# A change to a kernel

A Trainium2 kernel in raw Bass. Each change is traced through the code before it is run; then its result is given, and at the end why.

## The inputs

From the reference program:

~~~python
D_MODEL = 1024
BATCH = 1
SEQ = 256
DEPTH = 2
DEC_BATCH = 8
DEC_SEQ = 4
PAST_LEN = 1024
PAGE_SIZE = 128
N_MIXERS = 2
N_RET_LAYERS = (DEPTH + 1) // 2
N_MOBA_LAYERS = DEPTH // 2
RET_HEADS = 4
RET_DK = 256
RET_DV = 512
RET_CHUNK = 128
RET_QK = RET_HEADS * RET_DK
RET_V = RET_HEADS * RET_DV
MOBA_HEADS = 8
MOBA_DH = 128
MOBA_W = MOBA_HEADS * MOBA_DH
MOBA_BLOCK = 256
MOBA_TOPK = 3
MOBA_QBLK = 16
EPS = 1e-6
NEG = -1e30
kernel_name = "retnet_moba_hybrid_step"
_drawn_inputs = setup_inputs
def setup_inputs(seed: int = 0) -> dict:
    key = jax.random.key(seed)
    ks = jax.random.split(key, 20)
    n_pages = PAST_LEN // PAGE_SIZE
    used = DEC_BATCH * n_pages
    n_pool = used + max(1, used // 4)
    f32 = jnp.float32
    D = D_MODEL
    nrm = lambda k, shape, s: jax.random.normal(k, shape, f32) * s
    page_table = jax.random.permutation(ks[0], n_pool)[:used].reshape(DEC_BATCH, n_pages).astype(jnp.int32)
    return {
        "x_prompt": nrm(ks[1], (BATCH, SEQ, D), 1.0),
        "x_sample": nrm(ks[2], (DEC_BATCH, DEC_SEQ, D), 1.0),
        "c_prompt": nrm(ks[3], (BATCH, D), 1.0),
        "c_sample": nrm(ks[4], (DEC_BATCH, D), 1.0),
        "state_ret": nrm(ks[5], (N_RET_LAYERS, DEC_BATCH, RET_HEADS, RET_DK, RET_DV), 0.1),
        "cache_k": nrm(ks[6], (N_MOBA_LAYERS, n_pool, PAGE_SIZE, MOBA_HEADS, MOBA_DH), 1.0),
        "cache_v": nrm(ks[7], (N_MOBA_LAYERS, n_pool, PAGE_SIZE, MOBA_HEADS, MOBA_DH), 1.0),
        "page_table": page_table,
        "norm_g": 1.0 + nrm(ks[8], (DEPTH, D), 0.02),
        "w_ada": nrm(ks[9], (DEPTH, D, 3 * D), 0.5 * D ** -0.5),
        "b_ada": nrm(ks[10], (DEPTH, 3 * D), 0.02),
        "w_ret_in": nrm(ks[11], (N_RET_LAYERS, D, 2 * RET_QK + 2 * RET_V), D ** -0.5),
        "ret_gn_g": 1.0 + nrm(ks[12], (N_RET_LAYERS, RET_HEADS, RET_DV), 0.02),
        "w_ret_out": nrm(ks[13], (N_RET_LAYERS, RET_V, D), RET_V ** -0.5),
        "w_moba_in": nrm(ks[14], (N_MOBA_LAYERS, D, 4 * MOBA_W), D ** -0.5),
        "moba_q_g": 1.0 + nrm(ks[15], (N_MOBA_LAYERS, MOBA_DH), 0.02),
        "moba_k_g": 1.0 + nrm(ks[16], (N_MOBA_LAYERS, MOBA_DH), 0.02),
        "w_moba_out": nrm(ks[17], (N_MOBA_LAYERS, MOBA_W, D), MOBA_W ** -0.5),
    }
def setup_inputs(seed=0):
    import zlib
    import numpy as np
    out = dict(_drawn_inputs(seed))
    spreads = {}
    factors = {}
    for name, (base, spread) in spreads.items():
        noise = np.random.default_rng([zlib.crc32(name.encode()), seed]).standard_normal(out[name].shape)
        drawn = base * np.exp(spread * noise) if base else spread * noise
        out[name] = __import__('jax').numpy.asarray(drawn.astype(out[name].dtype))
    for name, factor in factors.items():
        out[name] = (out[name] * factor).astype(out[name].dtype)
    return out
~~~

## The kernel

This version passes the check below. Parts that the changes do not touch are left out, as marked.

~~~python
from contextlib import ExitStack
import numpy as np
import concourse.bass as bass
from concourse import mybir
F32 = mybir.dt.float32
F32R = mybir.dt.float32r
I32 = mybir.dt.int32
ALU = mybir.AluOpType
ACT = mybir.ActivationFunctionType
AX_X = mybir.AxisListType.X
P = 128
D = 1024
KT = D // P
CH = 512
NP = 256
NS = 8
TS = 4
ROWS = NP + NS * TS
RH, DK, DV = 4, 256, 512
MH, DH = 8, 128
PAGES = 8
PAST = PAGES * P
EPS = 1e-6
NEG = -1e30
RING = 4
ADA_FIRST, ADA_GATE = (2, 3, 0, 1), (4, 5)
RET_VT = RH * DV // P
# ... lines 28 to 34 stand in the diff
    for name, n in CONSTS:
        out[name] = (at, n)
        at += n
    return out, at
def const_table():
    where, width = const_columns()
    t = np.zeros((P, width), np.float64)
    p = np.arange(P)
    def put(name, a):
        at, n = where[name]
        t[:, at:at + n] = np.asarray(a, np.float64).reshape(P, n)
    put("ident", np.eye(P))
    put("rep", (p[:, None] % 32) == (p[None, :] % 32))
    put("pick_prompt", np.repeat((p % 32 == 0)[:, None], P, 1))
    put("pick_seq", (p[:, None] % 32) == 1 + (p[None, :] % 32) // TS)
    put("pick_den", (p[:, None] // 32 == p[None, :] // 32) & (p[:, None] % 4 == p[None, :] % 4)
        & ((p[:, None] % 8) // 4 == (p[None, :] % 8) // 4))
    gamma = 1.0 - 2.0 ** (-5.0 - np.arange(RH))
    i = np.arange(P)
    put("dec_p", (gamma[None, :, None] ** -(i[:, None, None] + 1.0)) * (i[None, None, :] >= i[:, None, None]))
    r = np.arange(32)
    same = (p[:, None] < 32) & (p[:, None] // TS == r[None, :] // TS) & (r[None, :] % TS >= p[:, None] % TS)
# ... lines 57 to 62 stand in the diff
    put("tie", np.repeat(np.array([[1, 2, 3, 4]]), P, 0))
    put("hmask", ((p[:, None] % 32) < 8) & ((p[:, None] % 32) // 4 == np.arange(2)[None, :]))
    put("eps", np.full((P, 1), EPS))
    dist = np.full((P, 3 * P), 1e33)
    d0 = p[:, None] - p[None, :]
    dist[:, 0:P] = np.where(d0 >= 0, d0, 1e33)
    d1 = P + p[:, None] - np.arange(2 * P)[None, :]
    dist[:, P:3 * P] = np.where(d1 >= 0, d1, 1e33)
    put("dist_p", dist)
    g, ii, h2, q = p // 32, (p % 32) // 8, (p % 8) // 4, p % 4
    slope = 2.0 ** (-8.0 * (2 * g + h2 + 1.0) / MH)
    kpos = (np.arange(PAGES)[:, None] * P + np.arange(32)[None, :]).reshape(-1)
    put("alibi", -slope[:, None] * (PAST + q[:, None] - kpos[None, :] - 32 * ii[:, None]))
# ... lines 76 to 78 left out
    put("alibi_new", np.where(ok, -slope[:, None, None] * (q[:, None, None] - key[None, None, :] % TS), NEG))
    return t.astype(np.float32)
ADA_AT = {RH - 1: [(0, c) for c in ADA_GATE]}
G_AFTER = 3
SPLIT = [("ret", h, b) for h in range(RH) for b in range(3)] + [("moba", c, 0) for c in range(6)]
LOW_BY = {u: "vector" if u[0] == "ret" and u[2] else "gpsimd" for u in SPLIT}
LOW_LAG = 2
def stream_units():
    units = [("ada", 0, c) for c in ADA_FIRST]
    for h in range(RH):
# ... lines 89 to 109 left out
def bank_plan():
    plan, count, turn = {}, [0] * 8, {"pair": 0, "misc": 0}
# ... lines 112 to 114 left out
    def misc(label):
        use(label, 6 + turn["misc"] % 2)
        turn["misc"] += 1
# ... lines 118 to 130 left out
    def turn_h(layer):
        for n in range(3):
            misc(("hT", layer, n, 0))
            misc(("hT", layer, n, 1))
    misc(("cT", 0))
    misc(("cT", 1))
    ada(0, ADA_FIRST)
    turn_h(0)
    def new(h, s):
        misc(("new", h, s, 0))
        misc(("new", h, s, 1))
    for h in range(RH):
        use(("part", "ret", h, 0), 4)
        pair(("row", "ret", h, 0, 0), ("row", "ret", h, 0, 1))
        for s in range(NS if h else 0):
            new(h - 1, s)
        use(("row", "ret", h, 0, 2), 5)
        project(("ret", h, 1))
        if h:
            for n in range(3):
                misc(("yT", h - 1, n))
        for n in range(3):
            misc(("qkT", h, n))
        project(("ret", h, 2))
# ... lines 155 to 167 stand in the diff
        misc(("yT", RH - 1, n))
    project(("rout", 0))
    ada(1, ADA_FIRST[:3])
    project(("rout", 1))
    ada(1, ADA_FIRST[3:] + ADA_GATE)
    turn_h(1)
    def turn_rows(which):
        for n in range(2):
            misc(("pT", which, n, 0))
            misc(("pT", which, n, 1))
    for c in range(6):
        use(("part", "moba", c), 4)
        pair(("row", "moba", c, 0), ("row", "moba", c, 1))
# ... lines 181 to 224 left out
def build(nc, t):
# ... lines 226 to 234 left out
    with ExitStack() as ctx:
# ... lines 236 to 240 left out
        ring = sb("ring", [P, RING, KT * CH])
        consts = sb("consts", [P, cwidth])
        X = sb("x_rows", [P, 3, D])
        mod_at = -(-nc.sbuf_base // 32) * 32
        mod = sb("modulation", [P, 3, 2, D])
        hT_at = -(-nc.sbuf_base // 32) * 32
        hT = sb("h_turned", [P, KT, ROWS])
        norm_b = sb("norm_gain", [P, D])
        bias_ada = sb("ada_bias", [P, CH])
        cT = sb("c_turned", [P, KT, 32])
        part = sb("partial", [P, CH])
        stat = sb("stats", [P, 96])
        ptab = sb("pages", [1, NS * PAGES], I32)
# ... lines 254 to 260 stand in the diff
        size = max(sum(int(np.prod(shape)) for _, shape in spec) for spec in (spec0, spec1))
        arena_at = -(-nc.sbuf_base // 32) * 32
        arena = sb("arena", [P, size])
        def place(spec):
            at, out = 0, {}
            for name, shape in spec:
                n = int(np.prod(shape))
                v = arena[:, at:at + n]
                if len(shape) == 2:
                    v = v.rearrange("p (a b) -> p a b", a=shape[0])
                if len(shape) == 3:
                    v = v.rearrange("p (a b c) -> p a b c", a=shape[0], b=shape[1])
                out[name] = v
# ... lines 274 to 279 left out
        L0, _ = place(spec0)
        kM = rounded("keys_by_sequence", (NS, DK), in_arena(spec0, "kM"))
        kmix = rounded("key_parts", (DK,), in_arena(spec0, "kmix"))
        vmix = rounded("value_parts", (DV,), in_arena(spec0, "vmix"))
        h_high = rounded("h_high", (KT, ROWS), hT_at)
# ... lines 285 to 291 left out
        c_rows = L0["kM"].rearrange("p a b -> p (a b)")[:, 0:D]
# ... lines 293 to 298 left out
        py = [L1["py"], norm_b[:, 512:768].rearrange("p (a b) -> p a b", a=2)]
# ... lines 300 to 306 left out
        bank = [ctx.enter_context(nc.psum_tensor(f"bank{b}", [P, CH], F32)) for b in range(8)]
        def const(name, pattern=None, **kw):
            at, n = cols[name]
            v = consts[:, at:at + n]
            return v.rearrange(pattern, **kw) if pattern else v
        ident = const("ident")
        SUMSQ, ROOT, RSTD, MEANVAR, SD, RSD = 0, 3, 6, 10, 16, 19
# ... lines 314 to 316 left out
        PEN, BMAX, MAXB, BIAS, SUMS, DENS = 58, 62, 66, 68, 74, 80
# ... lines 318 to 330 left out
        kM_ready, gate_ready, sT_ready = (sem(n) for n in ("kM_ready", "gate_ready", "sT_ready"))
        state_new = sem("state_new")
        state_out = [sem(f"state_out{i}") for i in range(2 * RH)]
# ... lines 334 to 345 left out
        prompt_state_out, k_out, rows_out = sem("prompt_state_out"), sem("k_out"), sem("rows_out")
        def wait_full(eng, label):
            b, n = plan[label]
            eng.wait_ge(full[b], n + 1)
            return bank[b]
        def wait_read(eng, label):
            b, n = plan[label]
            eng.wait_ge(free[b], n + 1)
# ... lines 354 to 357 left out
        def sealed(ins, label):
            ins.then_inc(full[plan[label][0]], 1)
        def read_out(ins, label):
            ins.then_inc(free[plan[label][0]], 1)
# ... lines 362 to 379 left out
        def _(sp):
# ... lines 381 to 406 left out
            for n, (kind, a, b) in enumerate(units):
# ... lines 408 to 426 left out
                elif kind == "ret":
                    src = t["w_ret_in"][0].rearrange("(k p) n -> p k n", p=P)
                    if b == 0:
                        sp.dma_start(w[:, :, 0:DK], src[:, :, a * DK:(a + 1) * DK]).then_inc(got, 16)
                        at = RH * DK + a * DK
                        sp.dma_start(w[:, :, DK:2 * DK], src[:, :, at:at + DK]).then_inc(got, 16)
                    else:
                        at = 2 * RH * DK + (b - 1) * RH * DV + a * DV
                        sp.dma_start(w, src[:, :, at:at + DV]).then_inc(got, 16)
# ... lines 436 to 471 left out
        def _(pe):
            opened = [0] * 8
            def open_bank(label):
                b, n = plan[label]
                assert opened[b] == n, label
                opened[b] += 1
                if n:
                    pe.wait_ge(free[b], n)
                return bank[b]
            def add_groups(tag):
                label = ("row",) + tag + (2,)
                o = open_bank(label)
                wait_read(pe, ("part",) + tag)
                sealed(pe.matmul(o[:, :], const("rep"), part[:, :], start=True, stop=True), label)
            def project(tag, xT, tiles, between=None, before_half=None):
                outs, halves = {}, len(tiles)
                for half in range(halves):
# ... lines 489 to 492 left out
                    for n in (2, 0, 1):
                        label = ("part",) + tag if n == 2 else ("row",) + tag + (n,)
                        if half == 0:
                            outs[n] = open_bank(label)
                        o = outs[n]
                        for k in range(KT):
                            kk = half * KT + k
                            if n == 2:
                                g = 32 * (k % 4)
                                last = pe.matmul(o[g:g + 32, :], xT[:, kk, NP:ROWS], w[:, k, :],
                                                 start=kk < 4, stop=ends and k >= 4)
                            else:
                                if between and half == 0:
                                    between(KT * n + k)
                                last = pe.matmul(o[:, :], xT[:, kk, n * P:(n + 1) * P], w[:, k, :],
                                                 start=kk == 0, stop=ends and k == KT - 1)
                        if ends:
                            sealed(last, label)
                        elif n == 1:
                            last.then_inc(half_used, 1)
                add_groups(tag)
            def project_parts(tag, unit, between=None):
# ... lines 515 to 519 left out
                o = open_bank(("part",) + tag)
                for k in range(KT):
                    g = 32 * (k % 4)
                    last = pe.matmul(o[g:g + 32, :], hT[:, k, NP:ROWS], w[:, k, :], start=k < 4, stop=k >= 4)
                sealed(last, ("part",) + tag)
                o = [open_bank(("row",) + tag + (i,)) for i in range(2)]
                for k in range(KT + LOW_LAG):
# ... lines 527 to 535 left out
                    if k >= LOW_LAG:
                        kk = k - LOW_LAG
                        pe.wait_ge(low_ready[LOW_BY[unit]], KT * m + kk + 1)
                        for i in range(2):
                            last = pe.matmul(o[i][:, :], xs[0][i][:, kk, :], low[:, kk, :], start=False,
                                             stop=kk == KT - 1)
                            if kk == KT - 1:
                                sealed(last, ("row",) + tag + (i,))
                            elif i == 1 and kk % 2:
                                last.then_inc(high_used, 1)
                add_groups(tag)
            def ada(layer, chunks):
                for c in chunks:
                    label = ("part", "ada", layer, c)
                    w = wait_unit(pe, ("ada", layer, c)).rearrange("p (k n) -> p k n", k=KT)
                    o = open_bank(label)
# ... lines 552 to 554 left out
                    for k in range(KT):
                        g = 32 * (k % 4)
                        last = pe.matmul(o[g:g + 32, :], cT[:, k, :], w[:, k, :], start=0 < k < 4, stop=k >= 4)
                    sealed(last, label)
                    for n, pick in ((0, "pick_prompt"), (1, "pick_seq")):
                        o = open_bank(("mod", layer, c, n))
                        wait_read(pe, label)
                        sealed(pe.matmul(o[:, :], const(pick), part[:, :], start=True, stop=True),
                               ("mod", layer, c, n))
            def turn(label, srcs):
                o = open_bank(label)
                for i, src in enumerate(srcs):
                    last = pe.transpose(o[:, i * P:(i + 1) * P], src, ident)
                sealed(last, label)
# ... lines 569 to 577 left out
            def turn_y(h):
                for n in range(3):
                    pe.wait_ge(y_ready, 3 * h + n + 1)
                    turn(("yT", h, n), [L0["y"][:, n, k * P:(k + 1) * P] for k in range(4)])
# ... lines 582 to 591 left out
            q, k, kd, v, qkT = (L0[x] for x in ("q", "k", "kd", "v", "qkT"))
            def new(h, s, j):
# ... lines 594 to 596 left out
                o = open_bank(("new", h, s, j))
                sealed(pe.matmul(o[:, :], kM[:, s, j * P:(j + 1) * P], vmix[:, :], start=True, stop=True),
# ... lines 599 to 603 left out
            for h in range(RH):
                project_parts(("ret", h, 0), ("ret", h, 0), new_of_head_before if h else None)
                project_parts(("ret", h, 1), ("ret", h, 1))
                if h:
                    turn_y(h - 1)
                for n in range(3):
                    wait_read(pe, ("row", "ret", h, 0, n))
                    turn(("qkT", h, n), [q[:, n, 0:P], q[:, n, P:DK], k[:, n, 0:P], k[:, n, P:DK]])
                project_parts(("ret", h, 2), ("ret", h, 2))
                for layer, c in ADA_AT.get(h, ()):
                    ada(layer, (c,))
                o = open_bank(("scores", h))
                for n in range(3):
                    wait_read(pe, ("qkT", h, n))
                    m = P if n < 2 else 32
# ... lines 619 to 633 stand in the diff
                    old = state_slot(h, s)
                    for j in range(2):
                        n = 2 * s + j
                        g = 32 * (n % 4)
                        last = pe.matmul(o[g:g + 32, :], L0["qpad"][:, j, 32 * s:32 * s + 32], old[:, j, :],
                                         start=0 < n < 4, stop=n >= 12)
                sealed(last, ("part", "o", h))
                o = open_bank(("row", "o", h, 0))
# ... lines 642 to 656 stand in the diff
                    wait_read(pe, ("yT", RH - 1, n))
            assert (RH - 1) * DV >= D and 2 * NS == 2 * KT
            project(("rout", 0), L0["yT"], [("rout", 0, 0), ("rout", 0, 1)],
                    lambda i: new(RH - 1, i // 2, i % 2), last_head_turned)
            ada(1, ADA_FIRST[:3])
            project(("rout", 1), L0["yT"], [("rout", 1, 0), ("rout", 1, 1)])
            ada(1, ADA_FIRST[3:] + ADA_GATE)
            turn_h(1)
            def turn_rows(k):
                which = c - 4
                i = k - (3, 5)[which]
                if 0 <= i < 4:
                    pe.wait_ge(qk_rows, 6 * (which + 1))
# ... lines 670 to 682 left out
            def sample_scores(s):
                o = open_bank(("QK", s))
# ... lines 685 to 688 left out
                for e in range(2):
                    for j in range(4):
                        for g in range(4):
                            last = pe.matmul(o[32 * g:32 * g + 32, 0:288], qs[:, g, j, e, :], kt[:, 2 * g + e, j, :],
                                             start=e == 0 and j == 0, stop=e == 1 and j == 3)
                sealed(last, ("QK", s))
            def sample_values(s):
                pe.wait_ge(P_ready, s + 1)
                o = open_bank(("PT", s))
# ... lines 698 to 700 left out
                sealed(pe.matmul(o[:, 3 * P:3 * P + 5], const("pick_den"), st(SUMS, 5), start=True, stop=True,
                                 skip_group_check=True), ("PT", s))
                o = open_bank(("PV", s))
                wait_read(pe, ("PT", s))
                for half in range(2):
                    vv = wait_unit(pe, ("v", s, half)).rearrange("p (i n) -> p i n", i=4)
                    for i in range(4):
                        for g in range(4):
                            last = pe.matmul(o[32 * g:32 * g + 8, 0:2 * DH], pts[:, half, g, i, :],
                                             vv[:, i, 2 * g * DH:2 * (g + 1) * DH], start=half == 0 and i == 0,
                                             stop=False)
                    if half == 0:
                        last.then_inc(v_half_used, 1)
                for g in range(4):
                    last = pe.matmul(o[32 * g:32 * g + 8, 0:2 * DH], pts[:, 2, g, 0, :],
                                     L1["v"][:, 2, 2 * g * DH:2 * (g + 1) * DH], start=False, stop=True)
                sealed(last, ("PV", s))
            def prompt_scores(h):
                o = open_bank(("pS", h))
                pe.matmul(o[:, 0:P], pqT[:, h, 0:P], pkT[:, h, 0:P], start=True, stop=True, skip_group_check=True)
                sealed(pe.matmul(o[:, P:3 * P], pqT[:, h, P:NP], pkT[:, h, :], start=True, stop=True,
                                 skip_group_check=True), ("pS", h))
            def prompt_values(h):
                pe.wait_ge(pP_ready, h + 1)
                turn(("pP", h), [L1["px"][:, j * P:(j + 1) * P] for j in range(3)])
                o = open_bank(("pO", h))
                wait_read(pe, ("pP", h))
                vh = [L1["v"][:, n, h * DH:(h + 1) * DH] for n in range(2)]
                pe.matmul(o[:, 0:DH], L1["pPT"][:, 0, :], vh[0], start=True, stop=True, skip_group_check=True)
                pe.matmul(o[:, DH:2 * DH], L1["pPT"][:, 1, :], vh[0], start=True, stop=False, skip_group_check=True)
                sealed(pe.matmul(o[:, DH:2 * DH], L1["pPT"][:, 2, :], vh[1], start=False, stop=True,
                                 skip_group_check=True), ("pO", h))
# ... lines 733 to 737 left out
            def prompt_tile(tag, xT, n):
                w = weights(tag)
                o = open_bank(("row",) + tag + (n,))
                for k in range(KT):
                    last = pe.matmul(o[:, :], xT[:, k, n * P:(n + 1) * P], w[:, k, :], start=k == 0, stop=k == KT - 1)
                sealed(last, ("row",) + tag + (n,))
            def sample_tile(tag):
                w = weights(tag)
                o = open_bank(("part",) + tag)
                for k in range(KT):
                    g = 32 * (k % 4)
                    last = pe.matmul(o[g:g + 32, :], hT[:, k, NP:ROWS], w[:, k, :], start=k < 4, stop=k >= 4)
                sealed(last, ("part",) + tag)
# ... lines 751 to 803 left out
        def _(act):
            readers = []
            def copy_part(tag):
# ... lines 807 to 809 left out
                read_out(nc.scalar.activation(part[:, :], o[:, :], ACT.Copy), ("part",) + tag)
                readers.append(("mod", tag[1], tag[2], 1) if tag[0] == "ada" else ("row",) + tag + (2,))
            def norm_rows(layer):
# ... lines 813 to 820 left out
                nc.scalar.activation(st(ROOT, 3), st(SUMSQ, 3), ACT.Sqrt, bias=const("eps"),
                                     scale=1.0 / D).then_inc(root, 1)
            def turned(dst, label, n):
                o = wait_full(act, label)
                m = P if n < 2 else 32
                read_out(nc.scalar.activation(dst[:, :, n * P:n * P + m],
                                              o[:, :].rearrange("p (k m) -> p k m", k=4)[:, :, 0:m], ACT.Copy), label)
            def high_weights(u, pairs):
                n, _ = split_at(u)
                w = wait_unit(act, u)
                for i in pairs:
# ... lines 832 to 837 left out
                    nc.scalar.activation(w_high[u[0] == "moba"][:, 2 * i:2 * i + 2, :].rearrange("p a b -> p (a b)"),
                                         w[:, 2 * i * CH:(2 * i + 2) * CH], ACT.Copy).then_inc(high_ready, 1)
            def turn_h(layer):
                for n in range(3):
                    for half in range(2):
# ... lines 843 to 846 left out
                        nc.scalar.activation(h_high[:, 4 * half:4 * half + 4, n * P:(n + 1) * P],
                                             o[:, :].rearrange("p (k m) -> p k m", k=4),
                                             ACT.Copy).then_inc(h_high_ready, 1)
            act.wait_ge(consts_in, 16)
            act.wait_ge(c_in, 32)
            nc.scalar.activation(c_rows, c_rows, ACT.Silu).then_inc(c_silu, 1)
            for c in ADA_FIRST:
                copy_part(("ada", 0, c))
                if c == ADA_FIRST[2]:
                    norm_rows(0)
            turn_h(0)
            act.wait_ge(h_ready, 3)
            high_weights(("ret", 0, 0), range(4))
            act.wait_ge(tables_in, 16)
            q, k, kd = L0["q"], L0["k"], L0["kd"]
            for h in range(RH):
                high_weights(("ret", h, 1), range(2))
# ... lines 864 to 870 stand in the diff
                    o = wait_full(act, label)
                    nc.scalar.activation(q[:, n, :], o[:, 0:DK], ACT.Copy,
# ... lines 873 to 879 stand in the diff
                    read_out(nc.scalar.activation(k[:, n, :], o[:, DK:2 * DK], ACT.Copy, scale=DK ** -0.5), label)
                high_weights(("ret", h, 2), range(2))
                copy_part(("ret", h, 1))
                high_weights(("ret", h, 2), range(2, 4))
                if h:
                    for n in range(3):
                        turned(L0["yT"][:, 4 * h - 4:4 * h, :], ("yT", h - 1, n), n)
                copy_part(("ret", h, 2))
                for n in range(3):
                    label = ("row", "ret", h, 2, n)
                    o = wait_full(act, label)
                    if h:
                        act.wait_ge(y_ready, 3 * (h - 1) + n + 1)
# ... lines 893 to 903 stand in the diff
                    nc.scalar.activation(st(SD + n), st(MEANVAR + 2 * n + 1), ACT.Sqrt,
                                         bias=const("eps")).then_inc(sd_ready, 1)
                    if h + 1 < RH:
                        high_weights(("ret", h + 1, 0), (n,) if n < 2 else (2, 3))
            for n in range(3):
                turned(L0["yT"][:, 4 * RH - 4:4 * RH, :], ("yT", RH - 1, n), n)
            copy_part(("rout", 0))
            for c in ADA_FIRST[:3]:
                copy_part(("ada", 1, c))
            copy_part(("rout", 1))
            norm_rows(1)
            copy_part(("ada", 1, ADA_FIRST[3]))
            copy_part(("ada", 1, ADA_GATE[0]))
            act.wait_ge(prompt_state_out, 16 * RH)
# ... lines 918 to 921 left out
            for c in range(6):
# ... lines 923 to 935 left out
                for n in range(3):
                    label = ("row", "moba", c, n)
                    done = 3 * c + n
                    if c < 4:
# ... lines 940 to 944 left out
                        nc.scalar.activation(st(MSD, 4), st(MS, 4), ACT.Sqrt, bias=const("eps"),
                                             scale=1.0 / DH).then_inc(msd_ready, 1)
# ... lines 947 to 961 left out
            def prompt_turned(h):
# ... lines 963 to 965 left out
                read_out(nc.scalar.activation(L1["pPT"].rearrange("p a b -> p (a b)"), o[:, 0:3 * P], ACT.Copy),
                         ("pP", h))
            def prompt_rows(h):
# ... lines 969 to 972 left out
                nc.scalar.activation(py[h % 2][:, 0, :], o[:, 0:DH], ACT.Copy, scale=st(PRS))
                read_out(nc.scalar.activation(py[h % 2][:, 1, :], o[:, DH:2 * DH], ACT.Copy, scale=st(PRS + 1)),
                         ("pO", h))
            def gate_values(c, tiles):
                act.wait_ge(h_joined, 2)
                for n in tiles:
# ... lines 979 to 982 left out
                    read_out(nc.scalar.activation(L1["G"][:, n, (c - 6) * CH:(c - 5) * CH], o[:, :], ACT.Silu), label)
            def head_turned(h):
                o = wait_full(act, ("pY", h))
                read_out(nc.scalar.activation(pyT[:, h, :], o[:, 0:NP], ACT.Copy), ("pY", h))
            def sequence_turned(s):
                o = wait_full(act, ("OT", s))
                read_out(nc.scalar.activation(
                    oT[:, :, TS * s:TS * s + TS].rearrange("p (g e) q -> p g e q", g=4),
                    o[:, 0:P].rearrange("p (g m) -> p g m", g=4)[:, :, 0:8].rearrange("p g (e q) -> p g e q", e=2),
                    ACT.Copy), ("OT", s))
# ... lines 993 to 997 left out
            for s in range(NS):
# ... lines 999 to 1010 left out
                for b in range(5):
# ... lines 1012 to 1016 left out
                    last = nc.scalar.activation(dst, src, ACT.Exp, bias=st(BIAS + b), accum_out=st(SUMS + b))
                last.then_inc(P_ready, 1)
# ... lines 1019 to 1021 left out
                nc.scalar.activation(L1["PTs"][:, 0:2, :].rearrange("p a b -> p (a b)"), o[:, 0:2 * P], ACT.Copy)
                nc.scalar.activation(st(DENS, 5), o[:, 3 * P:3 * P + 5], ACT.Copy, accum_out=st(DEN))
                read_out(nc.scalar.activation(L1["PTs"][0:32, 2, :], o[0:32, 2 * P:3 * P], ACT.Copy), ("PT", s))
# ... lines 1025 to 1028 left out
                if s == G_AFTER:
                    gate_values(7, range(3))
                    for half in range(2):
                        label = ("GT", half)
                        o = wait_full(act, label)
                        read_out(nc.scalar.activation(GT[:, 4 * half:4 * half + 4, :],
                                                      o[:, :].rearrange("p (k m) -> p k m", k=4)[:, :, 0:32],
                                                      ACT.Copy), label)
# ... lines 1037 to 1040 left out
        def _(pool):
# ... lines 1042 to 1044 left out
            pool.dma_start(L0["gn"], t["ret_gn_g"].rearrange("o h v -> o (h v)").partition_broadcast(P)
# ... lines 1046 to 1049 left out
            y, G = L0["y"], L0["G"]
# ... lines 1051 to 1053 left out
            for h in range(RH):
# ... lines 1055 to 1058 left out
                pool.wait_ge(k_parts, h + 1)
                nc.gpsimd.tensor_tensor(
                    kM[:, :, :], kmix[:, :].bitcast(F32).unsqueeze(1).broadcast_to([P, NS, DK]),
                    const("kmask_s").unsqueeze(2).broadcast_to([P, NS, DK]), ALU.mult).then_inc(kM_ready, 1)
                for n in range(3):
                    wait_read(pool, ("row", "ret", h, 2, n))
                    nc.gpsimd.tensor_tensor(G[:, n, :], G[:, n, :], L0["gn"][:, h * DV:(h + 1) * DV],
                                            ALU.mult).then_inc(gate_ready, 1)
                def gate_rows(n):
                    wait_read(pool, ("row", "o", h, n))
                    pool.wait_ge(gate_ready, 3 * h + n + 1)
                    nc.gpsimd.tensor_tensor(y[:, n, :], y[:, n, :], G[:, n, :], ALU.mult).then_inc(y_ready, 1)
                if h + 1 < RH:
# ... lines 1072 to 1078 stand in the diff
            pool.wait_ge(x_done, 3)
            pool.dma_start(gains[:, 0, :], t["moba_q_g"].partition_broadcast(P)).then_inc(gains_in, 16)
            pool.dma_start(gains[:, 1, :], t["moba_k_g"].partition_broadcast(P)).then_inc(gains_in, 16)
            nc.gpsimd.memset(L1["PTs"][:, 2, :], 0.0).then_inc(pool_zeroed, 1)
            for n in range(3):
                wait_full(pool, ("hT", 1, n, 1))
            nc.gpsimd.memset(L1["qd"], 0.0).then_inc(pool_zeroed, 1)
            pool.wait_ge(gains_in, 32)
            low_weights(pool, nc.gpsimd.tensor_tensor, ("moba", 0, 0))
            for c in range(5):
                low_weights(pool, nc.gpsimd.tensor_tensor, ("moba", c + 1, 0))
                if c == 4:
                    break
                which = c // 2
                for n in range(3):
                    wait_read(pool, ("row", "moba", c, n))
                    r = row_qk[:, which, n, (c % 2) * CH:(c % 2 + 1) * CH].rearrange("p (h d) -> p h d", h=4)
                    nc.gpsimd.tensor_tensor(r, r, gains[:, which, :].unsqueeze(1).broadcast_to([P, 4, DH]),
                                            ALU.mult).then_inc(qk_rows, 1)
# ... lines 1098 to 1100 left out
            def pad_queries(s):
# ... lines 1102 to 1104 left out
                for i in range(4):
                    for e in range(2):
# ... lines 1107 to 1109 left out
                        last = nc.gpsimd.tensor_copy(dst[:, :, :, e, at:at + TS],
                                                     qb[32 * i:32 * i + 32, :, e, :, TS * s:TS * s + TS])
                last.then_inc(qd_ready, 1)
# ... lines 1113 to 1115 left out
            for n in range(2):
                wait_full(pool, ("row", "moba", 5, n))
                ms = slice(n * P, (n + 1) * P)
                nc.gpsimd.tensor_tensor(hT[:, :, ms], h_high[:, :, ms].bitcast(F32), h_low[1][:, :, ms].bitcast(F32),
                                        ALU.add).then_inc(h_joined, 1)
            pool.wait_ge(h_joined, 2)
            for s in range(NS):
# ... lines 1123 to 1136 left out
                for n in range(2):
                    wait_read(pool, ("row", "moba", 6 + h // 4, n))
                    nc.gpsimd.tensor_tensor(py[h % 2][:, n, :], py[h % 2][:, n, :],
                                            L1["G"][:, n, h * DH:(h + 1) * DH], ALU.mult).then_inc(py_ready, 1)
            pool.wait_ge(rows_out, 48)
            pool.wait_ge(k_out, 48)
            pool.wait_ge(prompt_state_out, 16 * RH)
            for i in range(2 * RH):
                pool.wait_ge(state_out[i], 64)
        @block.vector
        def _(dve):
# ... lines 1148 to 1152 left out
            for b in range(8):
                last = nc.vector.memset(bank[b][:, :], 0.0)
            last.then_inc(psum_zeroed, 1)
            def h_scaled(layer):
                dve.wait_ge(root, layer + 1)
                link(nc.vector.reciprocal(st(RSTD, 3), st(ROOT, 3)))
                for n in range(3):
                    last = nc.vector.scalar_tensor_tensor(h_rows[:, n, :], X[:, n, :], st(RSTD + n),
                                                          mod[:, 0, n // 2, :], ALU.mult, ALU.mult)
                link(last)
            def h_shifted(layer):
                for n in range(3):
                    nc.vector.tensor_tensor(h_rows[:, n, :], h_rows[:, n, :], mod[:, 1, n // 2, :],
                                            ALU.add).then_inc(h_ready, 1)
            def modulation(layer, chunks):
                for c in chunks:
                    at = (c % 2) * CH
                    for n in range(2):
                        label = ("mod", layer, c, n)
                        o = wait_full(dve, label)
                        if c // 2 == 1:
                            dve.wait_ge(norm_in[layer], 16)
                            ins = nc.vector.scalar_tensor_tensor(mod[:, 0, n, at:at + CH], o[:, :], 1.0,
                                                                 norm_b[:, at:at + CH], ALU.add, ALU.mult)
                        else:
                            ins = nc.vector.tensor_copy(mod[:, 1 + c // 4, n, at:at + CH], o[:, :])
                        read_out(ins, label)
                        wait_read(dve, label)
            def turn_h(layer):
                for n in range(2):
                    for half in range(2):
# ... lines 1184 to 1187 left out
                        read_out(nc.vector.tensor_tensor(h_low[layer][:, ks, n * P:(n + 1) * P],
# ... lines 1189 to 1191 left out
            def add_to_x(tag, c, tiles=range(3)):
                cs = slice(c * CH, (c + 1) * CH)
                for n in tiles:
# ... lines 1195 to 1197 left out
                    read_out(nc.vector.tensor_tensor(tmp, o[:, :], mod[:, 2, n // 2, cs], ALU.mult), label)
                    wait_read(dve, label)
                    ins = nc.vector.tensor_tensor(X[:, n, cs], X[:, n, cs], tmp, ALU.add)
                    if c == 1:
                        ins.then_inc(x_done, 1)
            for half in range(2):
                label = ("cT", half)
                o = wait_full(dve, label)
                read_out(nc.vector.tensor_copy(cT[:, 4 * half:4 * half + 4, :],
# ... lines 1207 to 1211 left out
            h_shifted(0)
            turn_h(0)
            nc.vector.memset(L0["qpad"], 0.0)
            dve.wait_ge(tables_in, 16)
            v, qkT = L0["v"], L0["qkT"]
            def states(h, sequences):
                for s in sequences:
                    for j in range(2):
                        label = ("new", h, s, j)
                        o = wait_full(dve, label)
                        sv = state_slot(h, s)[:, j, :]
                        read_out(nc.vector.scalar_tensor_tensor(sv, sv, (1.0 - 2.0 ** (-5.0 - h)) ** TS, o[:, :],
                                                                ALU.mult, ALU.add), label)
# ... lines 1225 to 1231 stand in the diff
                for n in range(3):
                    label = ("row", "ret", h, 1, n)
                    o = wait_full(dve, label)
                    read_out(nc.vector.tensor_copy(v[:, n, :], o[:, :]), label)
                for n in range(3):
                    label = ("qkT", h, n)
                    o = wait_full(dve, label)
                    ins = nc.vector.tensor_copy(qkT[:, n, :, :].rearrange("p a b -> p (a b)"), o[:, :])
                    if n == 2:
                        for j in range(2):
                            ins = nc.vector.tensor_copy(
                                L0["qpad"][:, j, :].rearrange("p (s m) -> p s m", s=NS)[:, :, 0:TS],
                                o[:, j * P:j * P + 32].rearrange("p (s q) -> p s q", s=NS))
                    read_out(ins, label)
                low_weights(dve, nc.vector.tensor_tensor, ("ret", h, 2))
                wait_read(dve, ("row", "ret", h, 0, 2))
                nc.vector.tensor_tensor(kmix[2 * 32:P, :], L0["kx"][2 * 32:P, :], kmix[2 * 32:P, :].bitcast(F32),
                                        ALU.subtract).then_inc(k_parts, 1)
                wait_read(dve, ("row", "ret", h, 1, 2))
                link(nc.vector.tensor_copy(vmix[:, :], v[:, 2, :]))
                for at in (32, 96):
                    nc.vector.tensor_tensor(vmix[at:at + 32, :], v[at:at + 32, 2, :], vmix[at:at + 32, :].bitcast(F32),
                                            ALU.subtract).then_inc(v_parts, 1)
                for layer, c in ADA_AT.get(h, ()):
                    modulation(layer, (c,))
                o = wait_full(dve, ("scores", h))
# ... lines 1258 to 1263 stand in the diff
                    ALU.mult), ("scores", h))
                def layer_norm(n):
                    label = ("row", "o", h, n)
                    o = wait_full(dve, label)
                    link(nc.vector.bn_stats(st(BN, 6), o[:, :]))
                    nc.vector.bn_aggr(st(MEANVAR + 2 * n, 2), st(BN, 6)).then_inc(var_ready, 1)
                    dve.wait_ge(sd_ready, 3 * h + n + 1)
                    link(nc.vector.reciprocal(st(RSD + n), st(SD + n)))
                    if h:
                        wait_full(dve, ("yT", h - 1, n))
                    read_out(nc.vector.tensor_scalar(L0["y"][:, n, :], o[:, :], st(MEANVAR + 2 * n), st(RSD + n),
# ... lines 1275 to 1285 stand in the diff
            add_to_x(("rout", 1), 1)
            h_scaled(1)
            modulation(1, ADA_FIRST[3:])
            h_shifted(1)
            turn_h(1)
            modulation(1, ADA_GATE)
            dve.wait_ge(prompt_state_out, 16 * RH)
            for c in range(6):
                for n in range(3):
                    label = ("row", "moba", c, n)
                    done = 3 * c + n
                    o = wait_full(dve, label)
                    if c < 4:
                        dve.wait_ge(sq_ready, done + 1)
                        nc.vector.tensor_reduce(st(MS, 4), squares.rearrange("p (h d) -> p h d", h=4), AX_X,
                                                ALU.add).then_inc(ms_ready, 1)
# ... lines 1302 to 1304 left out
                        ins = nc.vector.scalar_tensor_tensor(dst, o[:, :].rearrange("p (h d) -> p h d", h=4),
                                                             DH ** -0.5 if c < 2 else 1.0,
                                                             st(RMS4, 4).unsqueeze(2).broadcast_to([P, 4, DH]),
                                                             ALU.mult, ALU.mult)
                    else:
                        ins = nc.vector.tensor_copy(L1["v"][:, n, (c - 4) * CH:(c - 3) * CH], o[:, :])
                    read_out(ins, label)
# ... lines 1312 to 1317 left out
            def prompt_max(h):
# ... lines 1319 to 1321 left out
                read_out(nc.vector.scalar_tensor_tensor(px, const("dist_p"), -(2.0 ** (-8.0 * (h + 1) / MH)),
                                                        o[:, 0:3 * P], ALU.mult, ALU.add), ("pS", h))
# ... lines 1324 to 1338 left out
            def output_rows(s):
# ... lines 1340 to 1342 left out
                link(nc.vector.tensor_scalar(st(PICK, 2), const("hmask"), st(RDEN), None, ALU.mult))
                if s:
                    wait_full(dve, ("OT", s - 1))
                link(nc.vector.tensor_scalar(L1["oc"], o[:, 0:DH], st(PICK), None, ALU.mult))
                read_out(nc.vector.scalar_tensor_tensor(L1["oc"], o[:, DH:2 * DH], st(PICK + 1), L1["oc"],
                                                        ALU.mult, ALU.add), ("PV", s))
            blocks = lambda a, n: a.rearrange("p (b m) -> p b m", b=n)
            for s in range(NS):
# ... lines 1351 to 1366 left out
                nc.vector.tensor_reduce(soft[:, 4:8], blocks(o[:, 0:2 * P], 4), AX_X, ALU.add)
                nc.vector.tensor_tensor(x[:, 0:2 * P], o[:, 0:2 * P], const("alibi"), ALU.add)
                read_out(nc.vector.tensor_tensor(x[:, 2 * P:288], o[:, 2 * P:288],
                                                 const("alibi_new", "p (s m) -> p s m", s=NS)[:, s, :], ALU.add),
# ... lines 1371 to 1377 left out
                link(nc.vector.tensor_reduce(soft[:, 192:200], rows, AX_X, ALU.add))
# ... lines 1379 to 1385 left out
                link(nc.vector.scalar_tensor_tensor(st(TIE, 4), bsum, st(LOW), const("tie"), ALU.is_equal, ALU.mult))
                link(nc.vector.tensor_reduce(st(TOPT), st(TIE, 4), AX_X, ALU.max))
                link(nc.vector.tensor_scalar(st(PEN, 4), st(TIE, 4), st(TOPT), NEG, ALU.is_equal, ALU.mult))
                link(nc.vector.tensor_tensor(st(BMAX, 4), bmax, st(PEN, 4), ALU.add))
# ... lines 1390 to 1392 left out
                link(nc.vector.tensor_scalar(st(BIAS + 4), st(MAXB), new_max, -1.0, ALU.max, ALU.mult))
                nc.vector.tensor_scalar(st(BIAS, 4), st(PEN, 4), st(BIAS + 4), None, ALU.add).then_inc(bias_ready, 1)
# ... lines 1395 to 1401 left out
            nc.vector.tensor_tensor(hT[:, :, NP:ROWS], oT, GT, ALU.mult).then_inc(yTs_ready, 1)
# ... lines 1403 to 1407 left out
_OUTS = [("y_prompt", (1, NP, D)), ("y_sample", (NS, TS, D)), ("state_prompt", (1, 1, RH, DK, DV)),
         ("state_sample", (1, NS, RH, DK, DV)), ("k_prompt", (1, 1, NP, MH, DH)), ("v_prompt", (1, 1, NP, MH, DH)),
# ... lines 1410 to 1424 left out
~~~

## The check

Each version is built for the chip and then run in the instruction-level simulator with its race detector on. The run must end, and the outputs must be finite and agree with the reference within bounds. A version can fail by a data race, a semaphore race, a deadlock, NaN or inf, wrong values, a read of memory that it has not written, or a refusal by the build. The simulator fills memory that was never written with NaN and refuses most reads of bytes that still belong to an earlier tile.

## Change 1, to the kernel above

~~~diff
--- before.py
+++ after.py
@@ -28,7 +28,7 @@
 CONSTS_FIRST = [("ident", P), ("rep", P), ("pick_prompt", P), ("pick_seq", P), ("eps", 1)]
 CONSTS = CONSTS_FIRST + [
     ("pick_den", P), ("dec_p", RH * P), ("dec_s", RH * 32), ("qdec_p", RH), ("kdec_p", RH), ("qdec_s", RH),
-    ("kdec_s", RH), ("kmask_s", NS), ("tie", 4), ("hmask", 2), ("dist_p", 3 * P), ("alibi", 2 * P),
+    ("kdec_s", RH), ("kdec_0", RH), ("cdec", RH), ("kmask_s", NS), ("tie", 4), ("hmask", 2), ("dist_p", 3 * P), ("alibi", 2 * P),
     ("alibi_new", NS * 32)]
 def const_columns():
     at, out = 0, {}
@@ -57,6 +57,8 @@
     put("dec_s", (gamma[None, :, None] ** -(p[:, None, None] % TS + 1.0)) * same[:, None, :])
     put("qdec_p", gamma[None, :] ** (i[:, None] + 1.0))
     put("kdec_p", gamma[None, :] ** (P - 1.0 - i[:, None]) * DK ** -0.5)
+    put("kdec_0", gamma[None, :] ** (2 * P - 1.0 - i[:, None]) * DK ** -0.5)
+    put("cdec", gamma[None, :] ** (P - 1.0 - i[:, None]))
     put("qdec_s", gamma[None, :] ** (p[:, None] % TS + 1.0))
     put("kdec_s", gamma[None, :] ** (TS - 1.0 - p[:, None] % TS) * DK ** -0.5)
     put("kmask_s", (p[:, None] % 32) // TS == np.arange(NS)[None, :])
@@ -155,13 +157,11 @@
         for layer, c in ADA_AT.get(h, ()):
             ada(layer, (c,))
         misc(("scores", h))
-        misc(("S1", h, 0))
-        misc(("S1", h, 1))
         use(("part", "o", h), 4)
         pair(("row", "o", h, 0), ("row", "o", h, 1))
         use(("row", "o", h, 2), 5)
-        misc(("S2", h, 0))
-        misc(("S2", h, 1))
+        misc(("S", h, 0))
+        misc(("S", h, 1))
     for s in range(NS):
         new(RH - 1, s)
     for n in range(3):
@@ -254,7 +254,7 @@
         spec0 = [("y", (3, DV)), ("G", (3, DV)), ("q", (3, DK)), ("k", (3, DK)), ("kd", (2, DK)),
                  ("kM", (NS, DK)), ("kx", (DK,)), ("kmix", (DK,)), ("vmix", (DV,)), ("v", (3, DV)),
                  ("qkT", (3, 4, P)), ("qpad", (2, NS * (32 + TS))),
-                 ("sT", (2, P)), ("sTs", (32,)), ("S1", (2, DV)), ("yT", (RET_VT, ROWS)), ("gn", (RH * DV,))]
+                 ("sT", (2, P)), ("sTc", (P,)), ("sTs", (32,)), ("S1", (2, DV)), ("yT", (RET_VT, ROWS)), ("gn", (RH * DV,))]
         spec1 = [("qbT", (MH * 4, 32)), ("qd", (2, D)), ("v", (3, D)),
                  ("kt", (MH * 4, 2 * P + 32)), ("G", (3, D)), ("x", (288,)), ("xe", (288,)), ("PTs", (3, P)),
                  ("px", (3 * P,)), ("pPT", (3, P)), ("oc", (P,)), ("py", (2, DH))]
@@ -619,15 +619,14 @@
                     for j in range(2):
                         last = pe.matmul(o[:, n * P:n * P + m], qkT[:, n, 2 + j, :], qkT[:, n, j, 0:m],
                                          start=j == 0, stop=j == 1, skip_group_check=True)
+                for j in range(2):
+                    last = pe.matmul(o[:, 2 * P + 32:3 * P + 32], qkT[:, 0, 2 + j, :], qkT[:, 1, j, :],
+                                     start=j == 0, stop=j == 1, skip_group_check=True)
                 sealed(last, ("scores", h))
                 for n in range(3):
                     wait_read(pe, ("row", "ret", h, 1, n))
-                for j in range(2):
-                    o = open_bank(("S1", h, j))
-                    sealed(pe.matmul(o[:, :], kd[:, 0, j * P:(j + 1) * P], v[:, 0, :], start=True, stop=True),
-                           ("S1", h, j))
                 o = open_bank(("part", "o", h))
-                pe.wait_ge(sT_ready, h + 1)
+                pe.wait_ge(sT_ready, 2 * h + 2)
                 pe.matmul(o[0:32, :], L0["sTs"], v[:, 2, :], start=True, stop=False)
                 for s in range(NS):
                     wait_unit(pe, ("state", h, s // 4))
@@ -642,15 +641,13 @@
                 sealed(pe.matmul(o[:, :], L0["sT"][:, 0, :], v[:, 0, :], start=True, stop=True), ("row", "o", h, 0))
                 o = open_bank(("row", "o", h, 1))
                 pe.matmul(o[:, :], L0["sT"][:, 1, :], v[:, 1, :], start=True, stop=False)
-                for j in range(2):
-                    wait_read(pe, ("S1", h, j))
-                    last = pe.matmul(o[:, :], qkT[:, 1, j, :], L0["S1"][:, j, :], start=False, stop=j == 1)
-                sealed(last, ("row", "o", h, 1))
+                sealed(pe.matmul(o[:, :], L0["sTc"], v[:, 0, :], start=False, stop=True), ("row", "o", h, 1))
                 add_groups(("o", h))
                 for j in range(2):
-                    o = open_bank(("S2", h, j))
-                    sealed(pe.matmul(o[:, :], kd[:, 1, j * P:(j + 1) * P], v[:, 1, :], start=True, stop=True),
-                           ("S2", h, j))
+                    o = open_bank(("S", h, j))
+                    for n in range(2):
+                        last = pe.matmul(o[:, :], kd[:, n, j * P:(j + 1) * P], v[:, n, :], start=n == 0, stop=n == 1)
+                    sealed(last, ("S", h, j))
             def last_head_turned():
                 turn_y(RH - 1)
                 for n in range(3):
@@ -864,7 +861,7 @@
                 copy_part(("ret", h, 0))
                 high_weights(("ret", h, 1), range(2, 4))
                 if h:
-                    wait_full(act, ("S2", h - 1, 1))
+                    wait_full(act, ("S", h - 1, 1))
                     act.wait_ge(kM_ready, h)
                 for n in range(3):
                     label = ("row", "ret", h, 0, n)
@@ -873,7 +870,7 @@
                                          scale=const("qdec_p" if n < 2 else "qdec_s")[:, h:h + 1])
                     if n < 2:
                         nc.scalar.activation(kd[:, n, :], o[:, DK:2 * DK], ACT.Copy,
-                                             scale=const("kdec_p")[:, h:h + 1])
+                                             scale=const(("kdec_0", "kdec_p")[n])[:, h:h + 1])
                     else:
                         nc.scalar.activation(L0["kx"], o[:, DK:2 * DK], ACT.Copy, scale=const("kdec_s")[:, h:h + 1])
                         nc.scalar.activation(kmix[:, :], o[:, DK:2 * DK], ACT.Copy, scale=const("kdec_s")[:, h:h + 1])
@@ -893,11 +890,6 @@
                     read_out(nc.scalar.activation(L0["G"][:, n, :], o[:, :], ACT.Silu), label)
                 for layer, c in ADA_AT.get(h, ()):
                     copy_part(("ada", layer, c))
-                if h:
-                    act.wait_ge(prompt_state_out, 16 * h)
-                for j in range(2):
-                    o = wait_full(act, ("S1", h, j))
-                    read_out(nc.scalar.activation(L0["S1"][:, j, :], o[:, :], ACT.Copy), ("S1", h, j))
                 copy_part(("o", h))
                 for n in range(3):
                     act.wait_ge(var_ready, 3 * h + n + 1)
@@ -1072,7 +1064,7 @@
                     low_weights(pool, nc.gpsimd.tensor_tensor, ("ret", h + 1, 0))
                 for n in range(3):
                     gate_rows(n)
-                wait_read(pool, ("S2", h, 1))
+                wait_read(pool, ("S", h, 1))
                 pool.dma_start(t["state_prompt"][0, 0, h].rearrange("(k p) v -> p k v", p=P),
                                L0["S1"]).then_inc(prompt_state_out, 16)
             pool.wait_ge(prompt_state_out, 16 * RH)
@@ -1225,7 +1217,6 @@
                     wait_read(dve, ("new", h, s, 1))
                     dve.sem_inc(state_new, 1)
             for h in range(RH):
-                gamma = 1.0 - 2.0 ** (-5.0 - h)
                 if h:
                     states(h - 1, range(NS))
                 low_weights(dve, nc.vector.tensor_tensor, ("ret", h, 1))
@@ -1258,6 +1249,8 @@
                 nc.vector.tensor_tensor(L0["sTs"], o[:, 2 * P:2 * P + 32],
                                         const("dec_s", "p (h m) -> p h m", h=RH)[:, h, :],
                                         ALU.mult).then_inc(sT_ready, 1)
+                nc.vector.tensor_scalar(L0["sTc"], o[:, 2 * P + 32:3 * P + 32], const("cdec")[:, h:h + 1],
+                                        None, ALU.mult).then_inc(sT_ready, 1)
                 read_out(nc.vector.tensor_tensor(
                     L0["sT"], o[:, 0:2 * P].rearrange("p (n m) -> p n m", n=2),
                     const("dec_p", "p (h m) -> p h m", h=RH)[:, h:h + 1, :].broadcast_to([P, 2, P]),
@@ -1275,11 +1268,12 @@
                                                      ALU.subtract, ALU.mult), label)
                 for n in range(3):
                     layer_norm(n)
+                if h:
+                    dve.wait_ge(prompt_state_out, 16 * h)
                 for j in range(2):
-                    label = ("S2", h, j)
+                    label = ("S", h, j)
                     o = wait_full(dve, label)
-                    S = L0["S1"][:, j, :]
-                    read_out(nc.vector.scalar_tensor_tensor(S, S, gamma ** P, o[:, :], ALU.mult, ALU.add), label)
+                    read_out(nc.vector.tensor_copy(L0["S1"][:, j, :], o[:, :]), label)
             states(RH - 1, range(NS))
             add_to_x(("rout", 0), 0)
             modulation(1, ADA_FIRST[:3])
~~~

### Trace

1. The hunks in diff order.
- `CONSTS`: adds `kdec_0` and `cdec`, 4 columns each.
- `const_table`: fills both tables.
- `bank_plan`: drops misc labels `("S1",h,0/1)`; renames `S2` to `S`.
- `spec0`: adds `sTc` (P) after `sT`.
- PE scores: a third product in columns 288:416 of the scores bank; the S1 matmuls go; the `sT_ready` threshold becomes 2h+2.
- PE output row 1: uses `sTc` and `v[:,0]` in place of `L0["S1"]`. The state is now one two-tile group per `("S",h,j)`.
- ACT: waits on `("S",h-1,1)`; `kd[:,0]` gets scale `kdec_0`; the S1 evacuation goes, along with its wait on `prompt_state_out`.
- Pool: waits on the read of `("S",h,1)`.
- DVE: writes `sTc` with a second increment of `sT_ready`; waits for `prompt_state_out`; copies `S` into `L0["S1"]`.

2. Constants and algebra. The old row 1 used q·gamma^(i+1) against a state weighted gamma^(127-j). In the new form, scores [key j, query i] come from `qkT[:,0,2+j,:]` (k) and `qkT[:,1,j,:]` (q, already carrying gamma^(i+1)). `cdec` at partition j is gamma^(127-j). The key already carries DK^-0.5. For j=0, i=0 both forms give gamma^128. The old final state was gamma^128·S1+S2, so key 0 of tile 0 has gamma^(128+127)=gamma^255; `kdec_0` at i=0 gives 2·128-1=255. Both agree. Values close.

3. Space. Is the arena larger? Old spec0: 1536+1536+768+768+512+2048+256+256+512+1536+1536+576+256+32+1024+4608+2048 = 19808 floats; new 19936. Spec1: 1024+2048+3072+9216+3072+288+288+384+384+384+128+256 = 20544. The maximum stays 20544. `consts` grows by 32 bytes. `kM`, `kmix` and `vmix` lie before `sTc`, so their aliases keep their places. No visible overflow.

4. Scores bank. 2P+32=288, 3P+32=416, under 512. Each group runs start then stop before the next start. The Trainium skill's PSUM page says a start clears the bits of the whole bank and not the data; earlier groups in the bank are complete, so their values stay. The new group has j=0 clear and j=1 add. The `qkT` waits for n=0,1,2 all precede it. It closes. The DVE operand `o[:,288:416]` is one PSUM input with a [P,1] SBUF scalar: legal.

5. Bank plan order. Per head, PE opens scores, part o (4), row o 0, row o 1, row o 2 (5), S 0, S 1. The plan lists the same. Two misc labels were removed, so the 6/7 alternation keeps its parity. No assertion or cycle appears here.

6. `sT_ready`. Increments come only from DVE: `sTs`, then `sTc`, two a head. h=0: threshold 2; h=1: 4; h=3: 8. Head h's second increment is required each time, and DVE cannot be a head ahead because it waits for `scores` of the next head. No semaphore ambiguity. `sTs` and `sTc` are covered by it.

7. What orders PE's read of `L0["sT"]`? DVE order after the scores: `sTs` with an increment, `sTc` with an increment, then the `read_out(nc.vector.tensor_tensor(L0["sT"], ...), ("scores", h))`. The last one increments only `free` of the scores bank, not `sT_ready`.
In the old code PE ran `open_bank(("S1", h, j))` for j=0,1 after the scores. With misc turning 6,7, if scores has bank 6, S1 0 has 7 and S1 1 has 6. Its `pe.wait_ge(free[b], n)` therefore demanded the scores' own read count, which is the completion of the `sT` write. That wait left with the S1 block.

8. Does another wait take its place? The new PE lines from the scores to the read are all printed:
- the three waits for `("row","ret",h,1,n)`: DVE reads of v, made before the scores work;
- `open_bank(("part","o",h))`: bank 4, whose earlier uses are partial rows already copied by ACT;
- `pe.wait_ge(sT_ready, 2 * h + 2)`: met by `sTc`, issued before `sT`;
- the `sTs` matmul, `wait_unit` for states, and sixteen state matmuls;
- `open_bank(("row","o",h,0))`: counts reads of labels planned earlier in its pair bank. Since nothing but part o is planned between scores and this label, each of those labels precedes scores, and its read cannot imply the `sT` write;
- `sealed(pe.matmul(o[:, :], L0["sT"][:, 0, :], ...))`.
Could `wait_unit(("state",h,...))` carry it? The load code is left out, but the only signal raised by the `sT` write is `free` of bank 6 or 7. DVE's next events, `layer_norm(n)`, wait for row o, which PE has not issued yet. So DVE offers no later signal that a load could use. Nothing printed makes a state load wait for that scores read.

9. First trip, h=0: after `sTc` completes the semaphore is 2. PE passes and walks to the `sT[:,0,:]` matmul while DVE may still be writing the 256 columns of `sT`. PE waits for `free` of the scores bank only at `("S",0,1)` or `("S",0,0)`, after both `sT` matmuls. The sixteen matmuls make stale data unlikely in time, but they establish no order: the engines are joined only by semaphores, as the Trainium skill's architecture page states. The same gap recurs at h=1,2,3. This is a write and a read of SBUF with nothing between them.

10. Remaining places. `kd`: ACT's overwrite waits for `full` of `("S",h-1,1)`, the last reader of both `kd` tiles; closes. `L0["S1"]`: DVE waits for 16h before overwriting it, and Pool's DMA follows the read of `("S",h,1)`; the copy for j=0 is an earlier instruction on the same DVE queue. PE no longer reads `S1`. `sTc` of head h+1 is written after `full` of scores h+1, which PE seals after its row o 1 matmul of head h; closes. ACT's removed wait guarded only its own S1 write. The DVE wait on 16h needs Pool's DMA of head h-1, which needs only earlier DVE copies, so no cycle.

11. Weighing. Arithmetic, space, bank order and the other reuse guards close. The one fault is the lost order from DVE's `sT` write to PE's `sT` read, present on every head from the first. A race detector that follows semaphores should report it at h=0, before any output is compared. The forecast is a data race on `sT`.

Verdict before the run: it fails with a data race (chance of passing: 4 in 100).

### Result

The version failed with a data race.

~~~text
RaceCondition: Single-core race (core 0)
READ(arena) without proper synchronization with prior op WRITE(arena) which is DVE instruction #61, but this READ is only synchronized with DVE instructions through #60.
Prior Instruction I-5901 : DVE TensorTensor out=[dt.float32@arena_set+11840:[[20544, 128], [1, 256]]] in=[dt.float32@bank7_set:[[512, 128], [1, 256]], dt.float32@consts_set+641:[[2215, 128], [0, 2], [1, 128]]] op=AluOpType.mult  update:S[bank_read7]++1
Current Instruction I-1657 :  PE Matmult wait:S[bank_read2]>=3 out=[dt.float32@bank2_set:[[512, 128], [1, 512]]] in=[dt.float32@arena_set+8192:[[20544, 128], [1, 512]], dt.float32@arena_set+11840:[[20544, 128], [1, 128]]] start_tensor_calc=True stop_tensor_calc=True tile_size=(128, 128) tile_position=(0, 0)  update:S[bank_full2]++1
~~~

## Trying a fix

Steps 7 to 9 found this. DVE instruction #61, I-5901, writes `sT` at arena offset 11840 and raises only `bank_read7`; I-1657 reads it, ordered through #60, `sTc`. PE needs the scores' read count before that matmul; one wait covers both `sT` tiles.

~~~diff
--- before.py
+++ after.py
@@ -639,4 +639,5 @@
                 sealed(last, ("part", "o", h))
                 o = open_bank(("row", "o", h, 0))
+                wait_read(pe, ("scores", h))
                 sealed(pe.matmul(o[:, :], L0["sT"][:, 0, :], v[:, 0, :], start=True, stop=True), ("row", "o", h, 0))
                 o = open_bank(("row", "o", h, 1))
~~~

The scores' read count is raised by the `sT` write itself, so both `sT` matmuls now follow it. No cycle arises: DVE needs only the sealed scores, not row o, to reach that write. The bank's next read count needs PE to open it for `S` afterwards, so the count is unambiguous. `sTc` shifts `sTs`, `S1`, `yT` and `gn` by 128 floats; an alias in left-out lines is the remaining, small risk. Chance of passing: 91 in 100.

The patched version passed the check.

The run confirms the cause and that the added wait suffices in the simulator; the patched version was not run on a chip. The patch cures the fault, and the `sTs` and state matmuls may still run before that write ends. Writing `sT` before `sTc` on DVE is another place to mend, which was not run.

## Why change 1 failed

The rule is on the Trainium skill's architecture page: engines synchronize only through semaphores, and unsynced access to the same memory is a real hazard. A signal on a compute instruction covers that instruction and the compute that came before it on its engine, not a later write on the same engine. Before the change, `open_bank(("S1", h, j))` protected these lines by reopening the scores bank. On a chip the code is exposed too; whether the sixteen state matmuls hide it in time is not run.

The trace in hindsight. The forecast was right. Step 7 decided it by asking what orders the read of `sT`, and step 8 ruled out the replacements; both conclusions hold. Step 1 miscounts: the loop `for n in range(3)` already makes three products in the scores bank, so the one in columns 288:416 is the fourth. Step 8 calls the waits on `("row","ret",h,1,n)` DVE reads of v; they count DVE's reads of the bank, which write `v`. Neither slip bears on the verdict. Step 3's sums, 19808 and 20544, recount correctly. Step 7's bank 6 was conditional; the scores took bank 7 at h=0, and the alternation works the same. Step 8 touched the left-out load code but argued from signals DVE could raise, which the result supports. Step 9's "unlikely in time" is a guess that no run shows. Its choice of `("S",0,1)` or `("S",0,0)` resolves to `("S",0,1)`. Step 10 found the other reuse guards closed, and the patched version's pass is consistent with that. Its "which needs only earlier DVE copies" is too narrow: on Pool that DMA also stands behind `low_weights` and `gate_rows`, and `gate_rows` waits for reads of the row o banks. No cycle follows, as the patched run ended.

To carry over. When a change deletes a product together with its bank openings, list every read and write that the deleted `free` wait had ordered. Then check that a remaining wait counts an increment raised by that access itself, by a later compute instruction (or a drain) on the same engine when the access is compute, or by an instruction of any engine that is itself ordered after the access by a wait or a drain. An increment of an earlier instruction does not cover it.
